# Expert-weight streaming split between the SP and ACT DMA queues, with the ring semaphore counts adjusted

A Trainium2 kernel in raw Bass, reviewed for correctness before it was run.

## The reference

~~~python
import math
import jax, jax.numpy as jnp
from jax import lax
import numpy as np
D_MODEL = 1024
BATCH = 1
SEQ = 256
DEPTH = 2
CHUNK = 64
N_MIXERS = 2
N_POOL_LAYERS = (DEPTH + 1) // 2
N_ATTN_LAYERS = DEPTH // 2
RMS_EPS = 1e-6
POOL_WINDOWS = (2, 4, 8, 16)
POOL_GROUPS = len(POOL_WINDOWS)
POOL_GW = D_MODEL // POOL_GROUPS
N_HEADS = 8
HEAD_DIM = 64
D_ATTN = N_HEADS * 2 * HEAD_DIM
Q_BLOCK = 128
ATTN_SCALE = HEAD_DIM ** -0.5
SUBLN_EPS = 1e-5
NEG_INF = -1e30
N_GROUPS = 4
EXPERTS_PER_GROUP = 8
N_EXPERTS = N_GROUPS * EXPERTS_PER_GROUP
TOP_K = 2
D_EXPERT = 512
DISPATCH_BLOCK = 256
kernel_name = "hybrid_pool_diffattn_hiermoe"
def rms_norm(x, g, eps=RMS_EPS):
    xf = x.astype(jnp.float32)
    y = xf * lax.rsqrt(jnp.mean(xf * xf, axis=-1, keepdims=True) + eps)
    return (y * g.astype(jnp.float32)).astype(x.dtype)
def alibi_slopes(n_heads):
    return jnp.array([2.0 ** (-8.0 * (h + 1) / n_heads) for h in range(n_heads)], dtype=jnp.float32)
def pool_mixer(h, w, scale):
    B, S, D = h.shape
    hf = h.astype(jnp.float32)
    outs = []
    for gi, win in enumerate(POOL_WINDOWS):
        hg = hf[..., gi * POOL_GW:(gi + 1) * POOL_GW]
        cs = jnp.cumsum(hg, axis=1)
        lagged = jnp.pad(cs[:, :-win], ((0, 0), (win, 0), (0, 0)))
        cnt = jnp.minimum(jnp.arange(S) + 1, win).astype(jnp.float32)
        mix = (cs - lagged) / cnt[None, :, None] - hg
        outs.append(jnp.einsum('bsc,cd->bsd', mix.astype(h.dtype), w[gi]))
    return jnp.concatenate(outs, axis=-1) * scale
def diff_attention(h, wq, wk, wv, wo, lq1, lk1, lq2, lk2, subln_g, layer_idx):
    B, S, _ = h.shape
    nb = S // Q_BLOCK
    q = (h @ wq).reshape(B, S, N_HEADS, 2, HEAD_DIM)
    k = (h @ wk).reshape(B, S, N_HEADS, 2, HEAD_DIM)
    v = (h @ wv).reshape(B, S, N_HEADS, 2 * HEAD_DIM)
    lam_init = 0.8 - 0.6 * math.exp(-0.3 * layer_idx)
    f32 = jnp.float32
    lam = (jnp.exp(jnp.sum(lq1.astype(f32) * lk1.astype(f32)))
           - jnp.exp(jnp.sum(lq2.astype(f32) * lk2.astype(f32))) + lam_init)
    slopes = alibi_slopes(N_HEADS)
    sk = jnp.arange(S)
    k_chunk = sk // CHUNK
    q_blocks = q.reshape(B, nb, Q_BLOCK, N_HEADS, 2, HEAD_DIM).transpose(1, 0, 2, 3, 4, 5)
    def one_block(args):
        qb, bi = args
        tq = bi * Q_BLOCK + jnp.arange(Q_BLOCK)
        s = jnp.einsum('bqhcd,bkhcd->bhcqk', qb, k).astype(f32) * ATTN_SCALE
        dist = jnp.abs(tq[:, None] - sk[None, :]).astype(f32)
        allowed = k_chunk[None, :] <= (tq // CHUNK)[:, None]
        bias = jnp.where(allowed[None], -slopes[:, None, None] * dist[None], NEG_INF)
        p = jax.nn.softmax(s + bias[None, :, None], axis=-1)
        a = (p[:, :, 0] - lam * p[:, :, 1]).astype(v.dtype)
        return jnp.einsum('bhqk,bkhe->bqhe', a, v)
    o = lax.map(one_block, (q_blocks, jnp.arange(nb)))
    o = o.transpose(1, 0, 2, 3, 4).reshape(B, S, N_HEADS, 2 * HEAD_DIM)
    o = rms_norm(o, subln_g, SUBLN_EPS) * (1.0 - lam_init)
    return o.reshape(B, S, D_ATTN) @ wo
def hier_moe(h, wg, bg, we, be, w1, w3, w2):
    B, S, D = h.shape
    N = B * S
    xf = h.reshape(N, D)
    f32 = jnp.float32
    g_prob = jax.nn.softmax((xf @ wg).astype(f32) + bg.astype(f32), axis=-1)
    g_p, g_idx = lax.top_k(g_prob, 1)
    e_logits = ((xf @ we).astype(f32) + be.astype(f32)).reshape(N, N_GROUPS, EXPERTS_PER_GROUP)
    e_in = jnp.take_along_axis(e_logits, g_idx[:, :, None], axis=1)[:, 0]
    top_v, top_i = lax.top_k(e_in, TOP_K)
    gate = g_p * jax.nn.softmax(top_v, axis=-1)
    e_flat = (g_idx * EXPERTS_PER_GROUP + top_i).reshape(-1)
    tok_flat = jnp.repeat(jnp.arange(N), TOP_K)
    w_flat = gate.reshape(-1)
    NK = N * TOP_K
    order = jnp.argsort(e_flat)
    e_sorted = e_flat[order]
    tok_sorted = tok_flat[order]
    w_sorted = w_flat[order]
    counts = jnp.bincount(e_flat, length=N_EXPERTS)
    padded = ((counts + DISPATCH_BLOCK - 1) // DISPATCH_BLOCK) * DISPATCH_BLOCK
    pad_end = jnp.cumsum(padded)
    pad_start = pad_end - padded
    off_start = jnp.cumsum(counts) - counts
    dest = pad_start[e_sorted] + jnp.arange(NK) - off_start[e_sorted]
    n_slots = NK + N_EXPERTS * DISPATCH_BLOCK
    n_blocks = n_slots // DISPATCH_BLOCK
    slot_tok = jnp.zeros((n_slots,), jnp.int32).at[dest].set(tok_sorted)
    slot_w = jnp.zeros((n_slots,), h.dtype).at[dest].set(w_sorted.astype(h.dtype))
    block_expert = jnp.minimum(
        jnp.searchsorted(pad_end, jnp.arange(n_blocks) * DISPATCH_BLOCK, side='right'),
        N_EXPERTS - 1)
    xs = xf[slot_tok].reshape(n_blocks, DISPATCH_BLOCK, D)
    def expert_block(args):
        xb, e = args
        a = jax.nn.silu(xb @ w1[e]) * (xb @ w3[e])
        return a @ w2[e]
    ys = lax.map(expert_block, (xs, block_expert)).reshape(n_slots, D)
    y = jnp.zeros((N, D), h.dtype).at[slot_tok].add(ys * slot_w[:, None])
    return y.reshape(B, S, D)
def setup_inputs(seed: int = 0) -> dict:
    key = jax.random.key(seed)
    ks = jax.random.split(key, 24)
    f32 = jnp.float32
    D = D_MODEL
    def nrm(k, shape, scale):
        return jax.random.normal(k, shape, f32) * scale
    return {
        "x": nrm(ks[0], (BATCH, SEQ, D), 1.0),
        "norm_mix_g": 1.0 + nrm(ks[1], (DEPTH, D), 0.02),
        "norm_ffn_g": 1.0 + nrm(ks[2], (DEPTH, D), 0.02),
        "pool_w": nrm(ks[3], (N_POOL_LAYERS, POOL_GROUPS, POOL_GW, POOL_GW), POOL_GW ** -0.5),
        "pool_scale": 1.0 + nrm(ks[4], (N_POOL_LAYERS, D), 0.02),
        "attn_wq": nrm(ks[5], (N_ATTN_LAYERS, D, D_ATTN), D ** -0.5),
        "attn_wk": nrm(ks[6], (N_ATTN_LAYERS, D, D_ATTN), D ** -0.5),
        "attn_wv": nrm(ks[7], (N_ATTN_LAYERS, D, D_ATTN), D ** -0.5),
        "attn_wo": nrm(ks[8], (N_ATTN_LAYERS, D_ATTN, D), D_ATTN ** -0.5),
        "attn_lq1": nrm(ks[9], (N_ATTN_LAYERS, HEAD_DIM), 0.1),
        "attn_lk1": nrm(ks[10], (N_ATTN_LAYERS, HEAD_DIM), 0.1),
        "attn_lq2": nrm(ks[11], (N_ATTN_LAYERS, HEAD_DIM), 0.1),
        "attn_lk2": nrm(ks[12], (N_ATTN_LAYERS, HEAD_DIM), 0.1),
        "attn_subln_g": 1.0 + nrm(ks[13], (N_ATTN_LAYERS, 2 * HEAD_DIM), 0.02),
        "moe_wg": nrm(ks[14], (DEPTH, D, N_GROUPS), D ** -0.5),
        "moe_bg": nrm(ks[15], (DEPTH, N_GROUPS), 0.01),
        "moe_we": nrm(ks[16], (DEPTH, D, N_EXPERTS), D ** -0.5),
        "moe_be": nrm(ks[17], (DEPTH, N_EXPERTS), 0.01),
        "moe_w1": nrm(ks[18], (DEPTH, N_EXPERTS, D, D_EXPERT), D ** -0.5),
        "moe_w3": nrm(ks[19], (DEPTH, N_EXPERTS, D, D_EXPERT), D ** -0.5),
        "moe_w2": nrm(ks[20], (DEPTH, N_EXPERTS, D_EXPERT, D), D_EXPERT ** -0.5),
        "final_g": 1.0 + nrm(ks[21], (D,), 0.02),
    }
def reference(x, norm_mix_g, norm_ffn_g, pool_w, pool_scale, attn_wq, attn_wk, attn_wv, attn_wo,
              attn_lq1, attn_lk1, attn_lq2, attn_lk2, attn_subln_g, moe_wg, moe_bg, moe_we, moe_be,
              moe_w1, moe_w3, moe_w2, final_g):
    for i in range(DEPTH):
        h = rms_norm(x, norm_mix_g[i])
        j = i // N_MIXERS
        if i % N_MIXERS == 0:
            x = x + pool_mixer(h, pool_w[j], pool_scale[j])
        else:
            x = x + diff_attention(h, attn_wq[j], attn_wk[j], attn_wv[j], attn_wo[j],
                                   attn_lq1[j], attn_lk1[j], attn_lq2[j], attn_lk2[j],
                                   attn_subln_g[j], i)
        h = rms_norm(x, norm_ffn_g[i])
        x = x + hier_moe(h, moe_wg[i], moe_bg[i], moe_we[i], moe_be[i],
                         moe_w1[i], moe_w3[i], moe_w2[i])
    return rms_norm(x, final_g)
_drawn_inputs = setup_inputs
def setup_inputs(seed=0):
    import zlib
    import numpy as np
    out = dict(_drawn_inputs(seed))
    spreads = {}
    factors = {'attn_lq1': 5.111,
     'attn_lk1': 8.0,
     'attn_subln_g': 10.373,
     'moe_bg': 9.282,
     'moe_be': 3.298,
     'final_g': 7.547,
     'attn_lq2': 8.0,
     'attn_lk2': 8.0}
    for name, (base, spread) in spreads.items():
        noise = np.random.default_rng([zlib.crc32(name.encode()), seed]).standard_normal(out[name].shape)
        drawn = base * np.exp(spread * noise) if base else spread * noise
        out[name] = __import__('jax').numpy.asarray(drawn.astype(out[name].dtype))
    for name, factor in factors.items():
        out[name] = (out[name] * factor).astype(out[name].dtype)
    return out
~~~

## The kernel before

This version passed the check below.

Parts that the change does not touch are left out, as marked.

~~~python
import math
from contextlib import ExitStack
import numpy as np
import concourse.bass as bass
from concourse import mybir
F32 = mybir.dt.float32
I32 = mybir.dt.int32
ALU = mybir.AluOpType
ACT = mybir.ActivationFunctionType
AX = mybir.AxisListType.X
P = 128
S, D = 256, 1024
TH = S // P
KT = D // P
NH, HD = 8, 64
NG, EPG = 4, 8
NE = NG * EPG
F = 512
JT = F // P
SB = 32
NB = 2
CAP = SB * NB
PASSES = S // CAP
E4 = P // SB
GPB = 8
BODY = GPB * E4
ITERS = NE // BODY
LONG = ((), (1,))
KPR = KT // E4
NGRP = NE // E4
ACC = 4
RING = 8
CH = 4096
CPE = 3
ACH = 8
WINDOWS = (2, 4, 8, 16)
RMS_EPS, SUB_EPS = 1e-6, 1e-5
BIG = 1024.0
PEN = 1e30
LAM_INIT = 0.8 - 0.6 * math.exp(-0.3)
LW = P + S
NR = NG + NE
assert GPB % 2 == 0 and NGRP % 2 == 0
assert (CPE * NE) % RING == 0 and ACH % RING == 0 and (CPE * BODY) % RING == 0
C_ID, C_U, C_ONE, C_DIST = 0, P, 2 * P, 3 * P
C_IOTA = C_DIST + LW
C_PLACE = C_IOTA + CAP
C_GROUP = C_PLACE + NE
C_GCOL = C_GROUP + NE
C_WR = C_GCOL + 4 * KT
C_RB = C_WR + 2 * KT * NR
C_ALL = C_RB + 2 * NR
REACH = P + max(WINDOWS)
BW = REACH + P
FILL_LAST = 1
FILL_NEXT = 3
# ... lines 57 to 95 left out
def build(nc, x, norm_mix_g, pool_w, pool_scale, wq, wk, wv, wo,
          moe_w1, moe_w3, moe_w2, final_g, pack, bands, heads, out):
    with ExitStack() as ctx:
        def sb(name, shape, dt=F32):
            return ctx.enter_context(nc.sbuf_tensor(name, shape, dt))
        def sem(name):
            return ctx.enter_context(nc.semaphore(name))
# ... lines 103 to 118 left out
        R = sb("R", [P, TH, NE + E4])
        W = sb("W", [P, TH, NE])
        A = sb("A", [P, TH, NE])
# ... lines 122 to 160 left out
        ps = ctx.enter_context(nc.psum_tensor("ps", [P, 8, 512], F32))
# ... lines 162 to 164 left out
        FIRST = (5, 7, 4, 6)
        EARLY = (0, 1, 2, 3)
        LOGITS, RANKS = (5, 7), (6, 5)
# ... lines 168 to 170 left out
        gt4_ps = ps[:, 7, :].rearrange("p (b s) -> p b s", b=NB)
        loaded = [sem(f"loaded{i}") for i in range(RING)]
        s_w = sem("s_w")
        s_x = [sem("s_x0"), sem("s_x1")]
# ... lines 175 to 214 left out
        STEPS = ("onehot", "gated", "xg", "xgc", "gu", "exp", "den", "sig", "gh", "act", "actT", "y", "yc_v", "yc_a",
                 "gt", "gtc", "sc", "shift", "passed", "wl0", "wl1", "wl2")
        def moe_sems(name):
            return {k: sem(f"{name}_{k}") for k in STEPS}
        s_xg1 = [sem("xg1_0"), sem("xg1_1")]
        s_xg1c = [sem("xg1c_0"), sem("xg1c_1")]
        main = moe_sems("m")
        more = [moe_sems("p0"), moe_sems("p1")]
        def use_before(layer):
            return layer * (CPE * NE + ACH) // RING
        def chunk_parts(layer, e, j):
            if j < 2:
                return (moe_w1, moe_w3)[j][layer, e, :, :].rearrange("(p k) n -> p (k n)", k=KT)
            return moe_w2[layer, e, :, :].rearrange("(p j) n -> p (j n)", j=JT)
        EARLY_C, ASIDE_C = RING + CPE - 1, CPE - 1
        SPARE_C, FILL_C, LATE_C = 2 * CPE - 1, RING + 2 * CPE - 1, 3 * CPE - 1
        LAST_C = CPE * (NE - 1)
        def swapped(e):
            return (CPE * e) % RING == RING - 1
        def attn_parts(c):
            w = (wv, wq, wk, wo)[c // 2]
            return w[0].rearrange("(k p) n -> p k n", p=P)[:, 4 * (c % 2):4 * (c % 2) + 4, :]
        def turned(number, t):
            return 2 * t + (4 if number == 1 else 0)
        def hT_gain(number):
            return gcol[:, (1, 0, 2)[number], :]
        block = ctx.enter_context(nc.Block())
        @block.sync
        def _(sp):
            def load(slot, src, signal):
                dst = ring[:, slot, :]
                if len(src.shape) == 3:
                    dst = dst.rearrange("p (k n) -> p k n", k=src.shape[1])
                sp.dma_start(dst, src).then_inc(signal, 16)
            def load_half(layer, c, half, signal):
                cols = slice(2048 * half, 2048 * half + 2048)
                sp.dma_start(ring[:, c % RING, cols], chunk_parts(layer, c // CPE, c % CPE)[:, cols]).then_inc(signal, 16)
            def load_quarter(layer, c, quarter, signal):
                cols = slice(1024 * quarter, 1024 * quarter + 1024)
                sp.dma_start(ring[:, c % RING, cols], chunk_parts(layer, c // CPE, c % CPE)[:, cols]).then_inc(signal, 16)
            def row(dst, src):
                return sp.dma_start(dst, src.to_broadcast([P] + list(src.shape[1:])))
# ... lines 257 to 263 left out
            used = (main["gu"], main["gu"], main["y"])
            w2_aside = chunk_parts(1, 0, CPE - 1)
            attn_used = ((s_vp, 6), (s_vp, 7), (s_q, NH), (s_q, NH), (s_q, NH), (s_q, NH), (s_wo, 3), (s_wo, 5))
            for layer in range(2):
                if layer == 1:
                    sp.dma_start(spare[:, :], chunk_parts(1, 1, CPE - 1)).then_inc(s_spare, 16)
                for slot in range(RING):
                    if layer == 1 and slot == RING - 2:
                        sp.wait_ge(s_o, NH)
                        sp.dma_start(aside[1], w2_aside[:, 2048:4096]).then_inc(s_aside, 16)
                        sp.wait_ge(s_os, NH)
                        sp.dma_start(late[:, :], chunk_parts(1, 2, CPE - 1)[:, 2048:4096]).then_inc(s_late, 16)
                    if layer == 1:
                        sp.wait_ge(*attn_used[slot])
                    c = slot + RING if layer == 1 and slot in (ASIDE_C, SPARE_C) else slot
                    load(slot, chunk_parts(layer, c // CPE, c % CPE), loaded[slot])
                if layer == 1:
                    sp.wait_ge(s_lg, 4)
                    sp.dma_start(aside[0], w2_aside[:, 0:2048]).then_inc(s_aside, 16)
                    sp.wait_ge(s_hn, 4)
                    sp.dma_start(x_sb.rearrange("p t n -> p (t n)"), chunk_parts(1, 2, CPE - 1)[:, 0:2048])\
                      .then_inc(s_late, 16)
                steady = CPE * BODY
                def stream(it, c):
                    e, j = divmod(c - RING, CPE)
                    sp.wait_ge(used[j], it * BODY + (layer * NE + e + 1))
                    load(c % RING, chunk_parts(layer, it * BODY + c // CPE, c % CPE), loaded[c % RING])
                for c in range(RING, steady):
                    if layer == 1 and c == LATE_C:
                        for quarter in range(2):
                            sp.wait_ge(s_half, quarter + 1)
                            load_quarter(1, c + 1, quarter, s_early)
                    elif layer == 1 and c == LATE_C + 1:
                        sp.wait_ge(used[1], NE + 1)
                        load_half(1, c, 1, loaded[c % RING])
                        load(LATE_C % RING, chunk_parts(1, *divmod(LATE_C + RING, CPE)), loaded[LATE_C % RING])
                    elif c == LAST_C:
                        sp.wait_ge(used[(c - RING) % CPE], layer * NE + (c - RING) // CPE + 1)
                        load_half(layer, c, 0, s_first)
                        sp.wait_ge(used[(c + 1 - RING) % CPE], layer * NE + (c + 1 - RING) // CPE + 1)
                        load_half(layer, c + 1, 0, s_first)
                        for j in range(2):
                            load_quarter(layer, c + j, 2, s_third)
                        for j in range(2):
                            load_quarter(layer, c + j, 3, loaded[(c + j) % RING])
                        sp.wait_ge(used[(c + 2 - RING) % CPE], layer * NE + (c + 2 - RING) // CPE + 1)
                        load_half(layer, c + 2, 0, s_fill)
                        load_quarter(layer, c + 2, 2, s_rows3)
                        load_quarter(layer, c + 2, 3, loaded[(c + 2) % RING])
                    elif c < LAST_C and (layer == 0 or c not in (EARLY_C, FILL_C, LATE_C + RING)):
                        stream(ITERS - 1, c)
                if layer == 1:
# ... lines 316 to 319 left out
                with sp.If(most > CAP):
                    sp.wait_ge(main["y"], NE * (layer + 1))
                    with sp.Fori(0, PASSES - 1) as m:
                        with sp.If(most > CAP * m + CAP):
                            with sp.Fori(0, NE) as e:
                                n = m * NE + e
                                for j in range(CPE):
                                    load(j, chunk_parts(layer, e, j), fb[f"wl{j}"])
                                sp.wait_ge(fb["y"], n + 1)
                                sp.sem_inc(fb["passed"], 1)
                if layer == 0:
                    for c in range(ACH):
                        e, j = divmod(CPE * NE - RING + c, CPE)
                        sp.wait_ge(used[j], e + 1)
                        load(c, attn_parts(c), loaded[c])
                        if c == 1:
                            sp.dma_start(late[:, 1536:1536 + 6 * HD], heads).then_inc(s_lam, 16)
# ... lines 337 to 343 left out
        def _(pe):
# ... lines 345 to 368 left out
            def wait_hT(number, t):
                pe.wait_ge(s_hT[0], 2 * number + t + 1)
                pe.wait_ge(s_hT[1], 7 if number == 2 else t + 1)
            def logits_of(layer, number, t):
                if layer == 0 or t == 0:
# ... lines 374 to 385 left out
            def token_counts():
                pe.matmul(ps[:, RANKS[0], 0:NE], ones, A[:, 0, :], start=True, stop=False)
                pe.matmul(ps[:, RANKS[0], 0:NE], ones, A[:, 1, :], start=False, stop=True).then_inc(s_count, 1)
            def gather(signal, u, r, bank=4, cols=slice(0, NB * P)):
                for q in range(KPR):
# ... lines 391 to 414 left out
            def other_blocks(layer):
                pe.wait_ge(s_route, layer + 1)
                most = pe.value_load(cnt[0:1, NE:NE + 1], min_val=0, max_val=S)
                with pe.If(most > SB):
# ... lines 419 to 422 left out
                    pe.wait_ge(s_xg1c[layer], E4)
            def group(s, g, u, placed, rounds, fullest, tokens, chunk, gates_of, first=False, last=None, short=False):
                def second_block(count, step):
                    if short:
# ... lines 427 to 432 left out
                def expert(k):
# ... lines 434 to 436 left out
                    if by_halves:
                        pe.wait_ge(s_first, 32 * (last + 1))
                        lo, hi = sorted((LAST_C % RING, (LAST_C + 1) % RING))
                    else:
                        lo, hi = sorted((chunk(k, 0), chunk(k, 1)))
                    w = ring[:, lo:hi + 1:hi - lo, :].rearrange("p m (k n) -> p m k n", k=KT)
                    def gate_up(b, kts):
                        for kt in kts:
                            if k == 0 and b == 0 and kt % KPR == 0:
                                pe.wait_ge(s["xgc"], rounds + (kt // KPR + 1 - E4))
                            for j in range(JT):
                                mm = pe.matmul(gu_ps[SB * j:SB * (j + 1), b, :, :], xg[:, u, kt, b, k, :],
# ... lines 449 to 456 left out
                    if by_halves:
                        pe.wait_ge(s_third, 32 * (last + 1))
                    gate_up(0, range(4, 6))
                    if by_halves:
# ... lines 461 to 469 left out
                    else:
                        pe.wait_ge(s["xgc"], rounds + k)
                    if k == 2 and last is None:
                        pe.wait_ge(s["gtc"], gates_of)
                    gather(s["xg"], 1 - u, k)
                    if last is not None:
                        pe.wait_ge(s_g4, last * E4 + k + 1)
                        for b in range(1 if short else NB):
                            for t in range(TH):
# ... lines 479 to 483 left out
                    if k == 1 and last is None:
                        pe.wait_ge(s["gated"], gates_of)
                        pe.wait_ge(s["xgc"], rounds + k + 1)
                        for b in range(1 if short else NB):
                            for t in range(TH):
# ... lines 489 to 503 left out
                    def outputs(w):
                        down(w, 0, range(0, 2))
                        if by_halves:
                            pe.wait_ge(s_rows3, 16 * (last + 1))
                        down(w, 0, range(2, 3))
                        if by_halves:
# ... lines 510 to 512 left out
                    def from_ring():
                        if by_halves:
                            pe.wait_ge(s_fill, 16 * (last + 1))
                            slot = (LAST_C + 2) % RING
                        else:
# ... lines 518 to 543 left out
                def wave(b, swap):
                    for i in range(4):
                        r, t = slice(SB * i, SB * (i + 1)), (i + swap) % 2
                        mm = pe.matmul(acc[:, t, i // 2, 256 * (i % 2):256 * (i % 2 + 1)], gateT[r, b, t * P:(t + 1) * P],
                                       y4[r, b, :], start=False, stop=False, skip_group_check=True)
                    return mm
                def scatter_one(k, n1, count):
                    pe.wait_ge(s_gtc4, last * E4 + k + 1)
                    pe.wait_ge(s["yc_v"], n1)
                    if short:
                        pe.sem_inc(s_wave1, 2)
                    else:
                        with pe.If(count > SB):
                            pe.wait_ge(s["yc_a"], n1)
                            for swap in range(2):
                                wave(1, swap).then_inc(s_wave1, 1)
                                pe.wait_ge(s_wave1, 2 * (last * E4 + k) + swap + 1)
                        with pe.Else():
                            pe.sem_inc(s_wave1, 2)
                    for swap in range(2):
                        mm = wave(0, swap).then_inc(s_wave, 1)
                        if swap == 0 or k < E4 - 1:
                            pe.wait_ge(s_wave, 2 * (last * E4 + k) + swap + 1)
                def scatter(blocks):
                    for t in range(TH):
                        for i in range(2):
                            for b in range(blocks):
                                mm = pe.matmul(acc[:, t, i, :], gateT[:, b, t * P:(t + 1) * P],
                                               y[:, b, 512 * i:512 * (i + 1)], start=False, stop=False,
                                               skip_group_check=True)
                            mm.then_inc(s["sc"], 1)
                for k in range(E4):
                    expert(k)
                if last is not None:
                    return
                most = None if short else fullest()
                for half in ("yc_v", "yc_a"):
                    pe.wait_ge(s[half], g * E4 + E4)
                if short:
                    scatter(1)
                elif most is None:
                    scatter(NB)
                else:
                    with pe.If(most > SB):
                        scatter(NB)
                    with pe.Else():
                        scatter(1)
            def experts(layer, rest):
                u0 = use_before(layer)
                def one_group(gg, short):
                    g = layer * NGRP + gg
                    def fullest():
                        return pe.value_load(cnt[0:1, NE + gg:NE + gg + 1], min_val=0, max_val=S)
                    def tokens(k):
                        e = gg * E4 + k
                        return pe.value_load(cnt[0:1, e:e + 1], min_val=0, max_val=S)
                    def chunk(k, j):
                        c = CPE * (gg * E4 + k) + j
                        ahead = 1 if layer == 1 and c >= RING and c % RING in (ASIDE_C, SPARE_C, LATE_C % RING) else 0
                        pe.wait_ge(loaded[c % RING], (u0 + c // RING + 1 - ahead) * 16)
                        if layer == 1 and c == LATE_C + 1:
                            pe.wait_ge(s_early, 32)
                        return c % RING
                    done = layer * (NGRP + 1) + gg + 1
                    group(main, g, gg % 2, done, done * E4, fullest, tokens, chunk, layer * (NGRP - 1) + gg + 1,
                          layer == 1 and gg == 0, layer if gg == NGRP - 1 else None, short)
                pe.wait_ge(s_route, layer + 1)
                most = pe.value_load(cnt[0:1, NE + NGRP + 1:NE + NGRP + 2], min_val=0, max_val=S)
                with pe.If(most < SB + 1):
                    for gg in range(NGRP):
                        one_group(gg, gg not in LONG[layer])
                    rest(len(LONG[layer]) > 0)
                with pe.Else():
                    other_blocks(layer)
                    for gg in range(NGRP):
                        one_group(gg, False)
                    rest(True)
            def passes(layer, most):
                fb = more[layer]
                with pe.Fori(0, PASSES - 1) as m:
                    with pe.If(most > CAP * m + CAP):
                        first_gather(fb, m * (NGRP + 1) + 1)
                        with pe.Fori(0, NGRP // 2) as pair:
                            for u in range(2):
# ... lines 628 to 631 left out
                                placed = m * (NGRP + 1) + pair * 2 + (u + 1)
                                group(fb, g, u, placed, placed * E4, lambda: None, lambda k: None, chunk, g + 1)
            pe.wait_ge(s_z, 1)
            pe.wait_ge(s_rows, 16)
# ... lines 636 to 640 left out
            for m in range(KT):
                at = (m // 2) * BW
                o = ps[:, m // 2, (m % 2) * S:(m % 2 + 1) * S]
                pe.matmul(o[:, 0:REACH], h_sb[:, 0, m * P:(m + 1) * P], band[:, at:at + REACH], start=True, stop=False,
                          skip_group_check=True)
                mm = pe.matmul(o[:, P:S], h_sb[:, 1, m * P:(m + 1) * P], band[:, at + REACH:at + BW], start=False, stop=True,
                               skip_group_check=True)
                if m % 2 == 1:
# ... lines 649 to 658 left out
                                       mixT[:, 2 * g + c, t * P:(t + 1) * P], pw[:, g, c, :],
                                       start=(c == 0), stop=(c == 1))
                mm.then_inc(s_po, 1)
            pe.wait_ge(s_c, 16)
            for t in range(TH):
                transposes(0, t)
            for t in range(TH):
                logits_of(0, 0, t)
            for t in range(TH):
                ranks(0, t)
                if t == TH - 1:
                    token_counts()
                first_blocks(0, t)
            def second_layer():
                transposes(1, 0)
                u = CPE * NE // RING + 1
                def matrix(c, kt):
                    return ring[:, c + kt // 4, :].rearrange("p (k n) -> p k n", k=4)[:, kt % 4, :]
                def value_product(bank, tokens, rows, cols):
                    for j in range(4):
                        mm = pe.matmul(ps[:, bank, :], tokens[:, j, :], matrix(rows, j)[:, 512 * cols:512 * cols + 512],
                                       start=(j == 0), stop=(j == 3))
                    mm.then_inc(s_vp, 1)
                pe.wait_ge(loaded[0], 16 * u)
                for j in range(4):
                    if j < 2:
                        pe.wait_ge(s_hT[1], 2 + j + 1)
                    mm = pe.matmul(ps[:, 0, :], hT[:, j, 0:P], matrix(0, j)[:, 0:512], start=(j == 0), stop=(j == 3))
                mm.then_inc(s_vp, 1)
                transposes(1, 1)
                pe.wait_ge(s_hT[0], 3)
                pe.wait_ge(loaded[1], 16 * u)
                value_product(1, hT[:, 4:8, 0:P], 1, 0)
                pe.wait_ge(s_vsum, 1)
                value_product(2, tok_sums[:, 3], 1, 1)
                pe.wait_ge(s_vsum, 2)
                value_product(3, tok_sums[:, 0], 0, 0)
                pe.wait_ge(s_vsum, 3)
                value_product(4, tok_sums[:, 1], 1, 1)
                value_product(5, tok_sums[:, 2], 0, 1)
                pe.wait_ge(s_vsum, 4)
                value_product(6, hT[:, 4:8, P:S], 1, 0)
                pe.wait_ge(s_vs[0], 2)
                pe.wait_ge(s_diag, 1)
                for t in range(TH):
                    mm = pe.matmul(ps[:, 4, t * P:(t + 1) * P], ones, diag[:, t, :], start=True, stop=True)
                mm.then_inc(s_rr, 1)
                def queries_keys(h):
                    if h < 2:
                        pe.wait_ge(s_vs[1 - h], 1)
                    else:
                        pe.wait_ge(s_qc, h - 1)
                    for i in range(2):
                        for kt in range(KT):
                            if h == 0 and kt % 4 == 0:
                                pe.wait_ge(loaded[2 + 2 * i + kt // 4], 16 * u)
                            mm = pe.matmul(ps[:, h % 2, i * S:(i + 1) * S], matrix(2 + 2 * i, kt)[:, h * P:(h + 1) * P],
                                           hT[:, kt, :], start=(kt == 0), stop=(kt == KT - 1))
                    mm.then_inc(s_q, 1)
                def scores(h):
                    pe.wait_ge(s_qc, h + 1)
                    if h == 0:
                        pe.wait_ge(s_vs[0], 6)
                        pe.wait_ge(s_vs[1], 5)
                    else:
                        pe.wait_ge(s_L, 2 * h)
                    for queries, keys in ((slice(0, P), slice(0, P)), (slice(P, S), slice(0, S))):
                        for c in range(2):
                            r = slice(HD * c, HD * (c + 1))
                            cols = slice(queries.start, queries.start + keys.stop)
                            mm = pe.matmul(ps[:, 2 + c, cols], qT[r, h, queries], kT[r, h, keys], start=True, stop=True)
# ... lines 730 to 738 left out
                def attend(h):
                    pe.wait_ge(s_aTc, h + 1)
                    if h >= 2:
                        pe.wait_ge(s_oTc, h - 1)
                    bank, e = ps[:, 5 + h % 2, :], slice(h * P, (h + 1) * P)
                    pe.matmul(bank[:, 0:P], aT[:, h % 2, 0:P], v_sb[:, 0, e], start=True, stop=True)
                    pe.matmul(bank[:, P:S], aT[:, h % 2, P:2 * P], v_sb[:, 0, e], start=True, stop=False)
                    pe.matmul(bank[:, P:S], aT[:, h % 2, 2 * P:3 * P], v_sb[:, 1, e], start=False, stop=True)\
                      .then_inc(s_o, 1)
                def turn_output(h):
                    pe.wait_ge(s_os, h + 1)
                    for t in range(TH):
                        mm = pe.transpose(ps[:, 5 + h % 2, S + t * P:S + (t + 1) * P], h_sb[:, t, h * P:(h + 1) * P], ident)
                    mm.then_inc(s_oT, 1)
                def project(t, heads):
                    for h in heads:
                        if h % 4 == 0:
                            pe.wait_ge(loaded[6 + h // 4], 16 * u)
                        pe.wait_ge(s_oTc, h + 1)
                        for i in range(2):
                            mm = pe.matmul(ps[:, 2 * t + i, :], qT[:, h, t * P:(t + 1) * P],
                                           matrix(6, h)[:, 512 * i:512 * (i + 1)], start=(h == 0), stop=(h == NH - 1))
                            if h == NH - 1 or (t, h, i) == (1, 3, 1):
                                mm.then_inc(s_wo, 1)
                for h in range(NH + 4):
                    if h < NH:
                        queries_keys(h)
                    if 1 <= h <= NH:
                        scores(h - 1)
                    if h == NH:
                        project(0, range(0, 2))
                    if 2 <= h <= NH + 1:
                        turn_weights(h - 2)
# ... lines 772 to 800 left out
                first_blocks(1, 1)
                experts(1, lambda fuller: more_passes(1))
            def more_passes(layer):
                most = pe.value_load(cnt[0:1, NE + NGRP:NE + NGRP + 1], min_val=0, max_val=S)
# ... lines 805 to 812 left out
        def _(act_e):
            chain = [0]
            def norm(count, t, squares=None):
                squares = h_sb[:, t, :] if squares is None else squares
                tokens = x_sb[:, t, :]
                if count == 0:
                    act_e.wait_ge(s_x[t], 16)
                else:
                    act_e.wait_ge(s_x2, (0, t + 1, 4 + 2 * t, 8 + 2 * t)[count])
                one = slice(t, t + 1)
# ... lines 823 to 839 left out
            def with_gain(layer, u, r, bank, cols):
                for q in range(KPR):
                    kt = KPR * r + q
                    ins = act_e.mul(xg[:, u, kt].rearrange("p b e s -> p (b e s)")[:, cols], xg_ps(bank)[:, q, cols],
                                    gcol[:, 1 + layer, kt:kt + 1])
                return ins
            def gathered(s, layer, u, r, number, bank=4):
                act_e.wait_ge(s["xg"], number)
                with_gain(layer, u, r, bank, slice(0, NB * P)).then_inc(s["xgc"], 1)
            def first_gathered(s, layer, rounds):
                for r in range(E4):
                    gathered(s, layer, 0, r, rounds + r + 1, FIRST[r])
            def first_blocks_gathered(layer):
                for r in range(E4):
                    act_e.wait_ge(main["xg"], layer * (NGRP + 1) * E4 + r + 1)
                    with_gain(layer, 0, r, EARLY[r], slice(0, P)).then_inc(main["xgc"], 1)
                act_e.wait_ge(s_route, layer + 1)
                most = act_e.value_load(cnt[0:1, NE:NE + 1], min_val=0, max_val=S)
                with act_e.If(most > SB):
                    for r in range(E4):
                        act_e.wait_ge(s_xg1[layer], r + 1)
                        with_gain(layer, 0, r, FIRST[r], slice(P, 2 * P)).then_inc(s_xg1c[layer], 1)
            def group(s, layer, g, u, rounds, gates, gates_of, last=False):
                for k in range(E4):
                    n1 = g * E4 + (k + 1)
                    act_e.wait_ge(s["gu"], n1)
                    act_e.activation(sg[:, 0, :, :], gu_ps[:, :, gates(k), :], ACT.Exp, scale=-1.0).then_inc(s["exp"], 1)
                    gathered(s, layer, 1 - u, k, rounds + k + 1)
                    if last:
                        act_e.wait_ge(s_gt4, layer * E4 + k + 1)
                        act_e.copy(gateT[:, :, :], gt4_ps).then_inc(s_gtc4, 1)
                        continue
                    if k == 1:
                        act_e.wait_ge(s["gt"], gates_of)
                        act_e.copy(gateT[:, :, :], gt_ps).then_inc(s["gtc"], 1)
                    act_e.wait_ge(s["y"], n1)
                    for i in (2, 3):
                        ins = act_e.copy(y[SB * k:SB * (k + 1), :, 256 * i:256 * (i + 1)],
                                         y_ps[SB * i:SB * (i + 1), :, :])
                    ins.then_inc(s["yc_a"], 1)
            def experts(layer):
                first_blocks_gathered(layer)
                with act_e.Fori(0, ITERS) as it:
                    for gg in range(GPB):
                        group(main, layer, it * GPB + (layer * NGRP + gg), gg % 2,
                              it * (GPB * E4) + (layer * (NGRP + 1) + gg + 1) * E4,
                              lambda k, gg=gg: int(swapped(gg * E4 + k)), layer * (NGRP - 1) + gg + 1, gg == NGRP - 1)
                fb = more[layer]
                most = act_e.value_load(cnt[0:1, NE + NGRP:NE + NGRP + 1], min_val=0, max_val=S)
                with act_e.If(most > CAP):
                    with act_e.Fori(0, PASSES - 1) as m:
                        with act_e.If(most > CAP * m + CAP):
                            first_gathered(fb, layer, m * ((NGRP + 1) * E4))
                            with act_e.Fori(0, NGRP // 2) as pair:
                                for u in range(2):
                                    group(fb, layer, m * NGRP + pair * 2 + u, u, (m * (NGRP + 1) + pair * 2 + (u + 1)) * E4, lambda k: 0, m * NGRP + pair * 2 + (u + 1))
            def route(layer):
                act_e.wait_ge(s_dg, 2 * layer + 1)
                act_e.activation(small[:, 400:408], small[:, 408:416], ACT.Exp).then_inc(s_eg, 1)
                act_e.wait_ge(s_dg, 2 * layer + 2)
                act_e.activation(small[:, 416:418], small[:, 418:420], ACT.Exp).then_inc(s_eg, 1)
            act_e.preload_act_table_set("natural_log_exp_and_others")
# ... lines 902 to 996 left out
        def _(ve):
# ... lines 998 to 1067 left out
            def rank(layer, t):
                ve.wait_ge(s_rk, 2 * layer + t + 1)
                then(ve.scalar_tensor_tensor(R[:, t, 0:NE], ps[:, RANKS[t], 0:NE], 1.0, A[:, t, :], ALU.add, ALU.mult))
                place_block(t, 0, 0, 0).then_inc(main["onehot"] if t == TH - 1 else s_place0, 1)
            def count_tokens(layer):
                most, total, rest = sm(640, NGRP), sm(640 + NGRP, 1), sm(640 + NGRP + 1, 1)
# ... lines 1074 to 1087 left out
                ins.then_inc(s_place0, 1)
            def gates(layer):
                eg, e2 = sm(400, TH, NG), sm(416, TH)
                gs, den, w1, w2 = sm(486, TH), sm(490, TH), sm(492, TH), sm(494, TH)
# ... lines 1092 to 1113 left out
            def gate_rows(s, n1, blocks, m):
# ... lines 1115 to 1127 left out
                ins.then_inc(s["actT"], 1)
            def group(s, g, gl, u, placed, tokens, gates, last=None, clear=None):
                def with_gates():
                    for t in range(TH):
# ... lines 1132 to 1173 left out
            def experts(layer):
# ... lines 1175 to 1178 left out
                with ve.Fori(0, ITERS) as it:
                    for gg in range(GPB):
                        def tokens(k, gg=gg):
                            return ve.value_load(cnt[0:1, bass.ds(it * BODY + (gg * E4 + k), 1)], min_val=0, max_val=S)
                        group(main, it * GPB + (layer * NGRP + gg), it * GPB + gg, gg % 2,
# ... lines 1184 to 1244 left out
                return ve.tensor_scalar(diag[:, t, :], ident, root_x[:, t:t + 1], None, ALU.mult)
            copy_hT(1, 0)
            factor_matrix(0)
            copy_hT(1, 1)
            ve.wait_ge(s_hT[1], 6)
            ve.wait_ge(s_hT[0], 4)
            first, second = hT[:, 0:4, :], hT[:, 4:8, :]
            then(ve.tensor_tensor(tok_sums[:, 0], first[:, :, P:S], second[:, :, P:S], ALU.add))
            then(ve.tensor_tensor(tok_sums[:, 1], tok_sums[:, 0], first[:, :, 0:P], ALU.subtract))
            ve.tensor_tensor(tok_sums[:, 3], second[:, :, 0:P], tok_sums[:, 1], ALU.subtract).then_inc(s_vsum, 1)
            upper_w, lower_w = (ring[:, slot, :].rearrange("p (k n) -> p k n", k=4) for slot in range(2))
            w11, w12, w21, w22 = (w[:, :, 512 * i:512 * (i + 1)] for w in (upper_w, lower_w) for i in range(2))
            ve.wait_ge(s_vp, 1)
            then(ve.tensor_tensor(w11, w12, w11, ALU.subtract))
            ve.sem_inc(s_vsum, 1)
            ve.wait_ge(loaded[1], 16 * (CPE * NE // RING + 1))
            then(ve.tensor_tensor(w12, w22, w12, ALU.subtract))
            ve.tensor_tensor(tok_sums[:, 2], first[:, :, 0:P], first[:, :, P:S], ALU.subtract)
            ve.wait_ge(s_vp, 3)
            then(ve.tensor_tensor(w22, w22, w11, ALU.subtract))
            ve.sem_inc(s_vsum, 1)
            ve.tensor_tensor(w21, w21, w22, ALU.subtract).then_inc(s_vsum, 1)
            factor_matrix(1).then_inc(s_diag, 1)
            ve.wait_ge(s_vs[1], 1)
            def value_sum(t, i, left, bank):
                ins = ve.tensor_tensor(v_sb[:, t, 512 * i:512 * (i + 1)], left, ps[:, bank, :], ALU.add)
                ins.then_inc(s_vs[0], 1)
            value_sum(0, 0, v_part, 1)
            ve.wait_ge(s_vp, 5)
            ve.tensor_tensor(v_part, v_part, ps[:, 4, :], ALU.add).then_inc(s_vs[0], 1)
            ve.wait_ge(s_vs[0], 2)
# ... lines 1276 to 1368 left out
_INS = ["x", "norm_mix_g", "pool_w", "pool_scale", "attn_wq", "attn_wk", "attn_wv", "attn_wo",
        "moe_w1", "moe_w3", "moe_w2", "final_g"]
def kernel(**inputs):
# ... lines 1372 to 1376 left out
    for name in _INS + ["pack", "bands", "heads"]:
        a = laid_out[name] if name in laid_out else np.ascontiguousarray(inputs[name])
        arrays[f"in_{name}"] = a
        args.append(nc.dram_tensor(f"in_{name}", a.shape, mybir.dt.from_np(a.dtype), kind="ExternalInput").ap())
    args.append(nc.dram_tensor("out_x", (1, S, D), F32, kind="ExternalOutput").ap())
# ... lines 1382 to 1385 left out
~~~

## The change

Most expert-weight chunks in the eight-slot ring are now loaded as two column halves. SP issues columns 0 to 2047 and ACT issues columns 2048 to 4095, right after the waits ACT already makes on `gu` and `y`, so that issue work is shared between two sequencers. Both halves signal the same `loaded[slot]` semaphore. `half_signals` and `attn_loaded` add the extra 16 per split chunk to every wait on that semaphore. Prologue chunks, layer 1's specially placed early chunks and the last expert keep their existing loads.

~~~diff
--- before.py
+++ after.py
@@ -228,13 +228,20 @@
             return moe_w2[layer, e, :, :].rearrange("(p j) n -> p (j n)", j=JT)
         EARLY_C, ASIDE_C = RING + CPE - 1, CPE - 1
         SPARE_C, FILL_C, LATE_C = 2 * CPE - 1, RING + 2 * CPE - 1, 3 * CPE - 1
         LAST_C = CPE * (NE - 1)
+        def in_halves(layer, c):
+            return RING * (1 + 2 * layer) <= c < LAST_C
+        def half_signals(layer, c):
+            mine = [(a, d) for a in range(2) for d in range(c % RING, CPE * NE, RING) if (a, d) <= (layer, c)]
+            return 16 * sum(in_halves(a, d) for a, d in mine)
         def swapped(e):
             return (CPE * e) % RING == RING - 1
         def attn_parts(c):
             w = (wv, wq, wk, wo)[c // 2]
             return w[0].rearrange("(k p) n -> p k n", p=P)[:, 4 * (c % 2):4 * (c % 2) + 4, :]
+        def attn_loaded(c):
+            return 16 * (CPE * NE // RING + 1) + half_signals(0, CPE * NE - RING + c)
         def turned(number, t):
             return 2 * t + (4 if number == 1 else 0)
         def hT_gain(number):
             return gcol[:, (1, 0, 2)[number], :]
@@ -286,9 +293,12 @@
                 steady = CPE * BODY
                 def stream(it, c):
                     e, j = divmod(c - RING, CPE)
                     sp.wait_ge(used[j], it * BODY + (layer * NE + e + 1))
-                    load(c % RING, chunk_parts(layer, it * BODY + c // CPE, c % CPE), loaded[c % RING])
+                    if in_halves(layer, c):
+                        load_half(layer, c, 0, loaded[c % RING])
+                    else:
+                        load(c % RING, chunk_parts(layer, it * BODY + c // CPE, c % CPE), loaded[c % RING])
                 for c in range(RING, steady):
                     if layer == 1 and c == LATE_C:
                         for quarter in range(2):
                             sp.wait_ge(s_half, quarter + 1)
@@ -599,9 +609,9 @@
                         return pe.value_load(cnt[0:1, e:e + 1], min_val=0, max_val=S)
                     def chunk(k, j):
                         c = CPE * (gg * E4 + k) + j
                         ahead = 1 if layer == 1 and c >= RING and c % RING in (ASIDE_C, SPARE_C, LATE_C % RING) else 0
-                        pe.wait_ge(loaded[c % RING], (u0 + c // RING + 1 - ahead) * 16)
+                        pe.wait_ge(loaded[c % RING], (u0 + c // RING + 1 - ahead) * 16 + half_signals(layer, c))
                         if layer == 1 and c == LATE_C + 1:
                             pe.wait_ge(s_early, 32)
                         return c % RING
                     done = layer * (NGRP + 1) + gg + 1
@@ -670,25 +680,24 @@
                     token_counts()
                 first_blocks(0, t)
             def second_layer():
                 transposes(1, 0)
-                u = CPE * NE // RING + 1
                 def matrix(c, kt):
                     return ring[:, c + kt // 4, :].rearrange("p (k n) -> p k n", k=4)[:, kt % 4, :]
                 def value_product(bank, tokens, rows, cols):
                     for j in range(4):
                         mm = pe.matmul(ps[:, bank, :], tokens[:, j, :], matrix(rows, j)[:, 512 * cols:512 * cols + 512],
                                        start=(j == 0), stop=(j == 3))
                     mm.then_inc(s_vp, 1)
-                pe.wait_ge(loaded[0], 16 * u)
+                pe.wait_ge(loaded[0], attn_loaded(0))
                 for j in range(4):
                     if j < 2:
                         pe.wait_ge(s_hT[1], 2 + j + 1)
                     mm = pe.matmul(ps[:, 0, :], hT[:, j, 0:P], matrix(0, j)[:, 0:512], start=(j == 0), stop=(j == 3))
                 mm.then_inc(s_vp, 1)
                 transposes(1, 1)
                 pe.wait_ge(s_hT[0], 3)
-                pe.wait_ge(loaded[1], 16 * u)
+                pe.wait_ge(loaded[1], attn_loaded(1))
                 value_product(1, hT[:, 4:8, 0:P], 1, 0)
                 pe.wait_ge(s_vsum, 1)
                 value_product(2, tok_sums[:, 3], 1, 1)
                 pe.wait_ge(s_vsum, 2)
@@ -710,9 +719,9 @@
                         pe.wait_ge(s_qc, h - 1)
                     for i in range(2):
                         for kt in range(KT):
                             if h == 0 and kt % 4 == 0:
-                                pe.wait_ge(loaded[2 + 2 * i + kt // 4], 16 * u)
+                                pe.wait_ge(loaded[2 + 2 * i + kt // 4], attn_loaded(2 + 2 * i + kt // 4))
                             mm = pe.matmul(ps[:, h % 2, i * S:(i + 1) * S], matrix(2 + 2 * i, kt)[:, h * P:(h + 1) * P],
                                            hT[:, kt, :], start=(kt == 0), stop=(kt == KT - 1))
                     mm.then_inc(s_q, 1)
                 def scores(h):
@@ -752,9 +761,9 @@
                     mm.then_inc(s_oT, 1)
                 def project(t, heads):
                     for h in heads:
                         if h % 4 == 0:
-                            pe.wait_ge(loaded[6 + h // 4], 16 * u)
+                            pe.wait_ge(loaded[6 + h // 4], attn_loaded(6 + h // 4))
                         pe.wait_ge(s_oTc, h + 1)
                         for i in range(2):
                             mm = pe.matmul(ps[:, 2 * t + i, :], qT[:, h, t * P:(t + 1) * P],
                                            matrix(6, h)[:, 512 * i:512 * (i + 1)], start=(h == 0), stop=(h == NH - 1))
@@ -858,13 +867,21 @@
                 with act_e.If(most > SB):
                     for r in range(E4):
                         act_e.wait_ge(s_xg1[layer], r + 1)
                         with_gain(layer, 0, r, FIRST[r], slice(P, 2 * P)).then_inc(s_xg1c[layer], 1)
-            def group(s, layer, g, u, rounds, gates, gates_of, last=False):
+            def second_half(layer, e, j):
+                c = RING + CPE * e + j
+                if in_halves(layer, c):
+                    act_e.dma_start(ring[:, c % RING, 2048:4096], chunk_parts(layer, c // CPE, c % CPE)[:, 2048:4096])\
+                         .then_inc(loaded[c % RING], 16)
+            def group(s, layer, g, u, rounds, gates, gates_of, last=False, refill=None):
                 for k in range(E4):
                     n1 = g * E4 + (k + 1)
                     act_e.wait_ge(s["gu"], n1)
                     act_e.activation(sg[:, 0, :, :], gu_ps[:, :, gates(k), :], ACT.Exp, scale=-1.0).then_inc(s["exp"], 1)
+                    if refill is not None:
+                        refill(k, 0)
+                        refill(k, 1)
                     gathered(s, layer, 1 - u, k, rounds + k + 1)
                     if last:
                         act_e.wait_ge(s_gt4, layer * E4 + k + 1)
                         act_e.copy(gateT[:, :, :], gt4_ps).then_inc(s_gtc4, 1)
@@ -872,8 +889,10 @@
                     if k == 1:
                         act_e.wait_ge(s["gt"], gates_of)
                         act_e.copy(gateT[:, :, :], gt_ps).then_inc(s["gtc"], 1)
                     act_e.wait_ge(s["y"], n1)
+                    if refill is not None:
+                        refill(k, 2)
                     for i in (2, 3):
                         ins = act_e.copy(y[SB * k:SB * (k + 1), :, 256 * i:256 * (i + 1)],
                                          y_ps[SB * i:SB * (i + 1), :, :])
                     ins.then_inc(s["yc_a"], 1)
@@ -882,9 +901,10 @@
                 with act_e.Fori(0, ITERS) as it:
                     for gg in range(GPB):
                         group(main, layer, it * GPB + (layer * NGRP + gg), gg % 2,
                               it * (GPB * E4) + (layer * (NGRP + 1) + gg + 1) * E4,
-                              lambda k, gg=gg: int(swapped(gg * E4 + k)), layer * (NGRP - 1) + gg + 1, gg == NGRP - 1)
+                              lambda k, gg=gg: int(swapped(gg * E4 + k)), layer * (NGRP - 1) + gg + 1, gg == NGRP - 1,
+                              lambda k, j, gg=gg: second_half(layer, gg * E4 + k, j))
                 fb = more[layer]
                 most = act_e.value_load(cnt[0:1, NE + NGRP:NE + NGRP + 1], min_val=0, max_val=S)
                 with act_e.If(most > CAP):
                     with act_e.Fori(0, PASSES - 1) as m:
@@ -1256,9 +1276,9 @@
             w11, w12, w21, w22 = (w[:, :, 512 * i:512 * (i + 1)] for w in (upper_w, lower_w) for i in range(2))
             ve.wait_ge(s_vp, 1)
             then(ve.tensor_tensor(w11, w12, w11, ALU.subtract))
             ve.sem_inc(s_vsum, 1)
-            ve.wait_ge(loaded[1], 16 * (CPE * NE // RING + 1))
+            ve.wait_ge(loaded[1], attn_loaded(1))
             then(ve.tensor_tensor(w12, w22, w12, ALU.subtract))
             ve.tensor_tensor(tok_sums[:, 2], first[:, :, 0:P], first[:, :, P:S], ALU.subtract)
             ve.wait_ge(s_vp, 3)
             then(ve.tensor_tensor(w22, w22, w11, ALU.subtract))
~~~

## The check

The check is the build for the chip, then a run in the instruction-level simulator with its race detector on. The run must end, and the outputs must be finite and agree with the reference within bounds. The ways it can end:

A. it passes
B. a data race: two accesses to the same memory (SBUF, PSUM or DRAM) that nothing orders, a PSUM bank conflict among them
C. a semaphore race: a wait that different increments can meet, or an increment or clear that is not ordered with a wait and can change what the wait sees
D. deadlock or hang: instructions wait on each other for ever, whether the build finds the cycle, the simulator stops, or the run times out
E. NaN or inf turns up in an output or on the way
F. wrong values: finite, but they differ from the reference by more than the check allows
G. a read of memory that was never written or still holds another tile's data, or an access out of bounds
H. the build refuses the kernel: no space, an operand or instruction that the hardware rules do not allow, or a check of the builder such as low-precision accumulation
I. the chip stops the program with an error

## The review, before the run

Constants: RING=8, CPE=3, NE=32, ITERS=1, 96 chunks per layer, LAST_C=93. `in_halves` therefore covers chunks 8..92 in layer 0 and 24..92 in layer 1.

**Do the issued halves match?** SP calls `load_half(layer, c, 0, ...)` for exactly the `in_halves` chunks that reach `stream`. ACT issues `c = RING + CPE * e + j` from `refill(k, 0)`, `refill(k, 1)` and `refill(k, 2)`. The last group's `continue` skips `refill(k, 2)`. That group has e=28..31, and j=2 gives c=94 or more, which is not split. Chunk 92 is e=28, j=0 and is issued before the `continue`. Chunk 91 is e=27, j=2, in group 6. No half is missing or doubled.

**Layer 1's special chunks.** Chunks 8, 9, 10, 13 and 16 are placed out of order, and all lie below 24. Chunk 24 replaces 16 in slot 0 (e=5, j=1), and both issuers wait for `gu` at 38. Safe.

**Counts.** `half_signals` sums the split chunks of one slot up to `(layer, c)`.
- Slot 0, layer 0, c=88: 12 loads plus 11 extra gives 368.
- The attention load brings it to 384. `attn_loaded(0)` is 16·13 + 16·11 = 384.
- Layer 1, c=24: base (13+3+1−1)·16 = 256, plus 16·(11+1) = 192, gives 448. Actual: 384, then chunks 0 and 16 (+32), then two halves (+32), also 448.
- Slot 5, c=93 is unsplit. Chunks 13..85 add ten extras in layer 0, and the attention load adds no more. This agrees.

All visible consumers were changed: `chunk`, the PE attention waits and the DVE wait on `loaded[1]`.

**Sharing one semaphore between two queues.** This place deserves the least trust. The Trainium skill's DMA page warns that two in-flight DMAs on one semaphore can satisfy a wait meant for only one of them. Here every wait asks for the full sum of both halves, and nothing waits on the intermediate value. An increment for c+8 cannot come early. SP waits on `used[j]`, and ACT waits on `gu` or `y` at the same `n1 = layer*32 + e + 1`. PE signals those only after it has passed the wait for chunk c. No other set of increments can meet the wait.

**Overwriting a live slot.** ACT's write follows `act_e.wait_ge(s["gu"], n1)` for j=0 and 1, and `act_e.wait_ge(s["y"], n1)` for j=2. These are the thresholds SP used for whole chunks. The two concurrent writes cover disjoint columns. Later writes (the last expert, the attention matrices, fallback passes) follow PE reads that waited for both halves.

**Deadlock.** Expert e's chunk 3e+1 needs ACT past the `y` wait of expert e−3. Chunk 3e needs `gu` of e−3, and chunk 3e+2 needs `gu` of e−2. ACT's other waits there (`xg`, `gt`) come from PE work in that same earlier expert. No cycle was found.

**Layout.** Each chunk is `[128, 4096]`, and ACT's source and destination both take 2048:4096, as `load_half(..., 1, ...)` would. The dtype stays F32. A plain HBM to SBUF copy issued from ACT is legal HWDGE.

**Python.** `refill` is the ninth positional parameter and `gg` is bound by default. Ignoring `it` is sound with ITERS=1. The fallback group passes no `refill`, and its `wl` semaphores are untouched.

**Numerics** are unchanged: the same bytes reach the same addresses.

The remaining doubt is an unshown wait on `loaded` with an old count, or a detector rule against two queues feeding one semaphore. The visible code gives no sign of either.

Chances: A 77%, B 6%, C 7%, D 4%, E 1%, F 2%, G 1%, H 2%, I 0%.

Forecast: A

## The result

The version passed the check. It also gave the right result on a Trainium2 chip.

## Which parts matter

Each of these was run through the same check:

- the change without its part at lines 290 to 603 (from `load(c % RING, chunk_parts(layer, it * BODY + c // CPE, c % CPE), load`) of the kernel before: failed with a data race ("RaceCondition: Single-core race (core 0) / WRITE(ring) without proper synchronization with prior op WRITE(ring) that updates loaded0 to 32, but this WRITE only waited on loaded0 >= 16. Both are SDMA packets (numbered per (queue, engine) ring, over the whole run, in the order their producers registered them): prior is packets on HWDGE queue of SP (qSPDynamicHW) engines 0,1,2,3,4,5,6,7,8,9,10,11,12,13,14,15 (#15 on engine 0); current is packets on HWDGE queue of Activation (qActDynamicHW) engines 0,1,2,3,4,5,6,7,8,9,10,11,12,13,14,15 (#0 on engine 0): diff")
- the change without its part at lines 674 to 690 (from `u = CPE * NE // RING + 1`) of the kernel before: failed with a data race ("RaceCondition: Single-core race (core 0) / READ(ring) without proper synchronization with prior op WRITE(ring) that updates loaded0 to 384, but this READ only waited on loaded0 >= 368. The prior op is SDMA packets on HWDGE queue of SP (qSPDynamicHW) engines 0,1,2,3,4,5,6,7,8,9,10,11,12,13,14,15 (#109 on engine 0). / Prior Instruction I-302 :  SP DMACopy wait:S[m_gu]>=30 out=[dt.float32@ring_set:[[32768, 128], [1024, 4], [1, 1024]]] in=[dt.float32@in_attn_wv_set:[[1024, 128], [131072, 4], [1, 1024]]] queue=qSPDynamicHW mode=Copy oob_is_err=True cce_op=Alu")

## Why

The change holds because each split chunk has three matching parts: an SP half, an ACT half, and 16 added to every visible wait that follows it on that slot. Both runs with a part left out bear on this pairing.

**Disjoint writes.** SP writes columns 0:2048 through `load_half(layer, c, 0, loaded[c % RING])`. ACT writes `ring[:, c % RING, 2048:4096]`. Both choose chunks with the same `in_halves(layer, c)`, and each issuer's loop reaches all of them, so no byte is written twice and none is left out.

Without the part at lines 290 to 603, SP loads whole chunks while ACT still loads second halves. The run failed with write against write on `ring`. The prior write brings `loaded0` to 32, while the later one waited only for 16. This can be counted out. Chunk 0 gives 16 and chunk 8 is the next in slot 0. ACT's first refill is `second_half(0, 0, 0)`, which is chunk 8, issued once PE has used chunk 0. The tool calls it packet #0 on ACT's queue. That part also holds the new wait in `chunk`; the reported pair does not test it.

**Reuse of a slot.** ACT issues j=0 and j=1 after `act_e.wait_ge(s["gu"], n1)` and j=2 after `act_e.wait_ge(s["y"], n1)`. With `n1 = g * E4 + (k + 1)` these are the counts SP waits for in `used[j]`. The lines in which PE raises them are left out, but the version before, which passed, let SP overwrite the whole slot at these same counts. Moving `refill(k, 2)` up to the `gu` wait would let ACT overwrite a `w2` chunk that is still to be read (not run).

**One semaphore, two queues.** The Trainium skill's page "DMA: Bandwidth & Descriptors" warns that two DMAs in flight on one semaphore can meet a wait meant for one of them. Here no visible wait asks for the middle value. `chunk` waits for `(u0 + c // RING + 1 - ahead) * 16 + half_signals(layer, c)`, which needs both halves. The next chunk in the slot cannot add to the sum early, since both its issuers wait for PE, and PE has passed this wait first.

**The carry across phases.** The extra 16s never go away, so every later absolute count must include them. In layer 0, slot 0 takes 12 loads, 11 of them split: 16·12 + 16·11 = 368. The attention matrix brings it to 384, which is `attn_loaded(0)`. The old wait, `16 * u`, is 208, and was met long before.

Without the part at lines 674 to 690 the run failed on this. A read of `ring` was ordered only to `loaded0 >= 368`, and the write of `in_attn_wv` that brings it to 384 was still unordered. The write waits for `S[m_gu]>=30`, which agrees with `divmod(CPE * NE - RING + c, CPE)` at c=0: (29, 1), so e + 1 = 30. That run left two PE waits stale, on `loaded[0]` and on `loaded[1]`; the message names only the first semaphore.

Layer 1 carries the same sum on. For c=24 the wait is 256 + 192 = 448, and the increments give 448.

**No cycle.** A split chunk is issued two or three experts ahead of its use. What ACT waits for in `group` before issuing it comes from PE work on earlier experts.

**Not settled.** No run isolates the wait in `chunk`, the waits for slots 2 to 7, the DVE wait on `loaded[1]`, or the ACT part. Nothing shown says whether the check's inputs reach the fallback passes or the branch for fuller experts. The effect on speed is not shown either.

## On a chip

The version also gave the right result on a Trainium2 chip, so what stays open is other timings of the two queues: the Trainium skill's page "DMA: Bandwidth & Descriptors" says that the DMA engines finish independently and that nothing orders DMAs across them. The code waits for the full sum of both halves, so it does not rely on which half lands first; the number of chip runs is not shown.

## The review in hindsight

The forecast was right. What decided it was counting real values on one slot across phases: "c=88: 12 loads plus 11 extra gives 368", then 384 for the attention load. These are the two numbers the tool printed when PE's attention waits on `loaded[0]` and `loaded[1]` were left at their old value.

The review also closed the shared semaphore with an argument rather than by trust: each wait takes the full sum, and chunk c+8 cannot add to it before PE has passed the wait for c. Pairing SP's chunks with ACT's, including the `continue` in the last group, covers the write race that appeared when SP's side was left whole.

Its remaining doubts, an old count in code that is left out and a detector rule against two queues on one semaphore, did not come true. No real flaw was found.

## What to carry to other kernels

When a load is split into two DMAs that signal one monotone semaphore, recount every later absolute wait on it, including those in later phases and on other engines; an old count does not hang but passes too early, and here one group of stale waits was a data race. Check that both issuers select the same pieces and cover disjoint bytes, since a whole load left beside a half load was a write race here. Where two queues share a semaphore, check that every wait asks for the full sum, and that the next load into the buffer is held back until each such wait has passed and the reads behind it have finished.
